# A change to a kernel

A Trainium2 kernel in raw Bass. Each change is traced through the code before it is run; then its result is given, and at the end why.

## The inputs

From the reference program:

~~~python
D_MODEL = 1024
BATCH = 1
SEQ = 512
DEPTH = 2
CTX_LEN = 256
GRID_W = 64
D_MIX = D_MODEL
W_ATTN = D_MIX // 4
W_FOURIER = D_MIX // 4
W_CONV = D_MIX // 4
W_POOL = D_MIX // 4
HEAD_DIM = 64
N_Q_HEADS = W_ATTN // HEAD_DIM
N_KV_HEADS = 2
Q_PER_KV = N_Q_HEADS // N_KV_HEADS
N_FOURIER_HEADS = 4
FOURIER_HEAD_DIM = W_FOURIER // N_FOURIER_HEADS
CONV_WIDTH = 31
POOL_WINDOWS = (2, 4, 8, 16)
POOL_GROUP = W_POOL // len(POOL_WINDOWS)
D_FF = -(-(8 * D_MODEL) // (3 * 256)) * 256
ROPE_THETA = 10000.0
Q_BLOCK = 128
EPS = 1e-6
ATTN_SCALE = HEAD_DIM ** -0.5
OFF_Q = 0
OFF_K = OFF_Q + N_Q_HEADS * HEAD_DIM
OFF_V = OFF_K + N_KV_HEADS * HEAD_DIM
OFF_F = OFF_V + N_KV_HEADS * HEAD_DIM
OFF_C = OFF_F + W_FOURIER
OFF_P = OFF_C + 2 * W_CONV
D_IN = OFF_P + W_POOL
RET_HEADS = 8
RET_DK = 64
RET_DV = 128
RET_CHUNK = 128
CONV_W = 1024
CONV_K = 3
MLA_HEADS = 8
MLA_NOPE = 128
MLA_ROPE = 64
MLA_DV = 128
Q_LORA = 384
KV_LORA = 256
ATTN_BLOCK = 128
ROPE_BASE = 10000.0
def setup_inputs(seed=0):
    out = dict(first_inputs(seed))
    for name, value in second_inputs(seed + 1).items():
        if name != "x":
            out[name + "_2"] = value
    return out
def setup_inputs(seed=0):
    import zlib
    import numpy as np
    out = dict(_drawn_inputs(seed))
    spreads = {}
    factors = {'g_norm1': 3.294,
     'q_norm_g': 8.0,
     'k_norm_g': 8.0,
     'conv_dw_b': 4.54,
     'conv_ln_g': 6.771,
     'conv_ln_b': 6.039,
     'pool_scale': 5.072,
     'post_norm_2': 3.716,
     'even_conv_b_2': 30.727,
     'ret_gn_2': 6.412,
     'q_a_norm_2': 8.0,
     'kv_a_norm_2': 4.925}
    for name, (base, spread) in spreads.items():
        noise = np.random.default_rng([zlib.crc32(name.encode()), seed]).standard_normal(out[name].shape)
        drawn = base * np.exp(spread * noise) if base else spread * noise
        out[name] = __import__('jax').numpy.asarray(drawn.astype(out[name].dtype))
    for name, factor in factors.items():
        out[name] = (out[name] * factor).astype(out[name].dtype)
    return out
~~~

## The kernel

This version passes the check below. Parts that the changes do not touch are left out, as marked.

~~~python
from contextlib import ExitStack
import numpy as np
import concourse.bass as bass
from concourse import mybir
F32 = mybir.dt.float32
F32R = mybir.dt.float32r
BF16 = mybir.dt.bfloat16
I32 = mybir.dt.int32
ALU = mybir.AluOpType
ACT = mybir.ActivationFunctionType
AX = mybir.AxisListType
P = 128
NX, NC = 512, 256
NT = NX + NC
DC = 8
QUARTER = (6, 5, 6, 5)
HID = max(QUARTER)
HN = 384
# ... lines 19 to 33 left out
        self.name, self.kc, self.n, self.j0, self.at = name, kc, n, j0, at
# ... lines 35 to 37 left out
    for name, kc, n in (
        [x for l in range(2) for x in (
            (f"win{l}", 8, 13), (f"wout{l}", 8, 8),
            *(x for q in range(4) for x in ((f"fin{l}{q}", 8, 2 * QUARTER[q]), (f"fout{l}{q}", QUARTER[q], 8))))]
        + [("eqk", 8, 8), ("ev", 8, 8), ("eg", 8, 8), ("eout0", 8, 8), ("econv", 8, 32), ("eout1", 8, 8),
           ("oin", 8, 6), ("ogate", 8, 8), ("oq", 3, 12), ("ok", 2, 8), ("ov", 2, 8), ("oout", 8, 8)]
# ... lines 44 to 48 left out
GEMMS = plan()
GEMM = {g.name: g for g in GEMMS}
# ... lines 51 to 59 left out
NTH = plain_count()
# ... lines 61 to 84 left out
BANK, RANK = bank_table()
# ... lines 86 to 117 left out
        before = mod_before(k)
# ... lines 119 to 133 left out
TWO_FIRST = ("win0", "fin00", "win1", "fin10", "oin")
THIRD = {GEMM[name].j0 + 2: name for name in TWO_FIRST}
def ring_order():
    panels = [("panel", j) for g in GEMMS for j in range(g.j0, g.j0 + g.n)]
# ... lines 138 to 140 left out
    cut = GEMM["wout0"].j0 + 2
# ... lines 142 to 173 left out
def wait(eng, sem, value):
    if value > 0:
        eng.wait_ge(sem, value)
# ... lines 177 to 228 left out
OPS, _at = {}, 0
for _name, _n in (("win0", 8), ("mix0", mix_ops(0)), ("fin00", 8), ("win1", 8), ("mix1", mix_ops(1)),
                  ("fin10", 8), ("eqk", 8), ("eg", 8), ("econv", 8), ("oin", 8), ("latent", 5), ("attn", 8), ("end", 0)):
    OPS[_name] = _at
    _at += _n
def build_program(nc, d):
    stack = ExitStack()
    with stack:
# ... lines 237 to 240 left out
        def sb(name, width, dt=F32):
            t = at(name, width, dt, top[0])
            top[0] += (width * 4 + 63) // 64 * 64
            return t
        X = sb("resid", DC * NT)[:, :].rearrange("p (c t) -> p c t", c=DC)
        scratch_hi = top[0]
        XH = sb("operand_hi", DC * NT, F32R)[:, :].rearrange("p (c t) -> p c t", c=DC)
        scratch_lo = top[0]
        XL = sb("operand_lo", DC * NT, F32R)[:, :].rearrange("p (c t) -> p c t", c=DC)
        ring = [sb(f"ring{s}", DC * P) for s in range(RING)]
        whi = [sb(f"whi{s}", DC * P, F32R) for s in range(2)]
        wlo = [sb(f"wlo{s}", DC * P, F32R) for s in range(2)]
        par = sb("par", NPAR)
        con = sb("con", NCON)
        cosT, sinT = sb("cosT", NX), sb("sinT", NX)
        rope_tables = top[0] - 2 * NX * 4
        afac = sb("afac", 32)
# ... lines 258 to 264 stand in the diff
        def pa(name):
            a, w = PAR[name]
            return par[:, a:a + w]
        def co(name):
            a, w = CON[name]
            return con[:, a:a + w]
# ... lines 271 to 274 left out
        projf = sb("proj", 6 * NT)
# ... lines 276 to 290 left out
        W = [sb(f"work{s}", NT) for s in range(8)]
# ... lines 292 to 318 left out
        UA = at("whole_first", 4 * NT, F32, region + 2 * NT * 4)[:, :].rearrange("p (c t) -> p c t", c=4)
        UB = at("whole_second", 4 * NT, F32, region + (HID + 2) * NT * 4)[:, :].rearrange("p (c t) -> p c t", c=4)
# ... lines 321 to 329 left out
        Y = at("layer_y", 8 * NX, F32, region + 16 * NX * 4)[:, :].rearrange("p (c t) -> p c t", c=8)
# ... lines 331 to 336 left out
        rB, r2B, cosR, sinR = (at(x, NX, F32, zone + 8 * NT * 4 + i * NX * 4) for i, x in enumerate(("root_rows", "root_squared", "cos_root", "sin_root")))
# ... lines 338 to 346 left out
        SG = sb("silu_gate", 8 * NX)[:, :].rearrange("p (c t) -> p c t", c=8)
        QR = X[:, :, NX:NT]
        kr = sb("k_rope", NX)
# ... lines 350 to 352 left out
        LQH, LQL = (at(f"latent_q_{x}", 3 * NX, F32R, region + 16 * NX * 4 + x_at * 4)[:, :].rearrange("p (c t) -> p c t", c=3)
# ... lines 354 to 356 left out
        LAT = at("latent", 5 * NX, F32, region + 8 * NX * 4)[:, :].rearrange("p (c t) -> p c t", c=5)
        WL = [at(f"work_latent{s}", NX, F32, region + s * NX * 4) for s in range(8)]
        WY = [at(f"work_out{s}", NX, F32, region + (8 + s) * NX * 4) for s in range(8)]
        gain = at("gain_rows", DC * P, F32, rope_tables)
# ... lines 361 to 376 left out
        F, S = ps("prod0", 1024), ps("prod1", 2048)
        G = [F, S[:, 0:1024]]
        M0, M1, MM = S[:, 1024:2048], ps("misc1", 512), ps("misc2", 512)
        UB4 = M0[:, 0:HN], M0[:, 512:512 + HN], M1[:, 0:HN], MM[:, 0:HN]
        def sem(name):
            return stack.enter_context(nc.semaphore(name))
        ring_landed = [sem(f"ring_landed{s}") for s in range(RING)]
        panel_done = sem("panel_done")
        bank_free = [sem("bank_free0"), sem("bank_free1")]
# ... lines 386 to 399 left out
        rope_landed, out_landed = sem("rope_landed"), sem("out_landed")
        sq_ready, sq_used, sd_ready, rs_ready = sem("sq_ready"), sem("sq_used"), sem("sd_ready"), sem("rs_ready")
        square_ready, square_added = sem("square_ready"), sem("square_added")
        t_ready, operand, operand_lo, odd_lo = sem("t_ready"), sem("operand"), sem("operand_lo"), sem("odd_lo")
        resid_ready = sem("resid_ready")
        conv_tick, dve_step, act_step = sem("conv_tick"), sem("dve_step"), sem("act_step")
        ft_ready, ft_copied, dft_landed, dft_used, fy_copied = (
            sem("ft_ready"), sem("ft_copied"), [sem(f"dft_landed{s}") for s in range(6)], sem("dft_used"), sem("fy_copied"))
        pair_scores, pair_negmax, pair_exp, pair_probs, pair_turned, pair_copied, pair_weighed = (
            sem("pair_scores"), sem("pair_negmax"), sem("pair_exp"), sem("pair_probs"), sem("pair_turned"), sem("pair_copied"),
            sem("pair_weighed"))
        mp_ready, rb_ready, turned, turn_copied = sem("mp_ready"), sem("rb_ready"), sem("turned"), sem("turn_copied")
        qk_normed, rot_ready, rope_done = sem("qk_normed"), sem("rot_ready"), sem("rope_done")
        scores_ready, negmax_ready, exp_done = sem("scores_ready"), sem("negmax_ready"), sem("exp_done")
        probs_ready, probsT_ready, probsT_copied, pv_done = (
            sem("probs_ready"), sem("probsT_ready"), sem("probsT_copied"), sem("pv_done"))
        ln_sum, ln_centered, ln_scaled, ln_act, pool_ready = (
            sem("ln_sum"), sem("ln_centered"), sem("ln_scaled"), sem("ln_act"), sem("pool_ready"))
# ... lines 418 to 424 stand in the diff
            sem("token_square"), sem("token_bias"), sem("token_root"), sem("token_out"))
        def landed(eng, what):
            r = PLACE[what]
            eng.wait_ge(ring_landed[r % RING], 16 * (r // RING + 1))
        def freed(eng, j):
            eng.wait_ge(bank_free[BANK[j]], RANK[j])
        def last(name):
# ... lines 432 to 437 stand in the diff
            return (M0[:, 512:1024], MM[:, 0:512])[a] if step == 1 else (F[:, 512:1024], S[:, 512:1024])[a]
        def token_bank(h, b):
            return ((F[:, 0:512], F[:, 512:1024], S[:, 0:512], S[:, 512:1024]), (M0[:, 0:512], M0[:, 512:1024], M1[:, 0:512], MM[:, 0:512]))[h][b]
        def token_resid(h, b):
            return X[:, 4 * h + b, 0:NX]
        block = stack.enter_context(nc.Block())
        @block.sync
        def _(sp):
            sp.dma_start(par[:, :], d["par"]).then_inc(par_landed, 16)
            for s in range(4):
                sp.dma_start(X[:, 2 * s:2 * s + 2, :], d["xt"][:, 2 * s:2 * s + 2, :]).then_inc(x_landed[s], 16)
# ... lines 449 to 529 left out
        def _(pool):
# ... lines 531 to 544 left out
            for g in GEMMS:
                for p in range(g.n):
# ... lines 547 to 555 left out
                    if g.name[:4] == "wout" and p == 0 or g.name == "fin00" and p == 0:
                        pool.wait_ge(lo_ready, NTH[j] - 1)
                    pool.wait_ge(hi_ready, NTH[j])
                    nc.gpsimd.tensor_tensor(wlo_of(j)[:, 0:w], ring[PLACE["panel", j] % RING][:, 0:w],
                                            whi_of(j)[:, 0:w].bitcast(F32), ALU.subtract).then_inc(lo_ready, 1)
        @block.tensor
        def _(pe):
            n = dict(sq=0, inst=0, rope=0, turn=0, added=0, direct=0, spread=0, fy=0)
            def panel(name, p, high, low, width, first, stop, order=range(DC), ready=None):
# ... lines 565 to 573 stand in the diff
                        ready(k)
                    passes = ((0, whi_of(j), high(k)), (1, whi_of(j), low(k)), (2, wlo_of(j), high(k)))
# ... lines 576 to 582 stand in the diff
            def big(name, high, low, width, ready=0, after=None, hidden=None, begin=0, panels=None):
                g = GEMM[name]
                def first_ready(k):
                    if name in MODULATED and k % 2:
                        pe.wait_ge(odd_lo, DC // 2 * MODULATED.index(name) + k // 2 + 1)
                    elif hidden is not None:
# ... lines 589 to 602 stand in the diff
            xh, xl = (lambda k: XH[:, k, :]), (lambda k: XL[:, k, :])
            def halves(q):
                a, b, c, d = UB4
                first, second = slice(0, HN), slice(HN, NT)
                steps = ((a, (XH[:, 0:4, first], XL[:, 0:4, first])), (c, (TH[1], TL[1])), (a, (TH[0], TL[0])),
                         (b, (XH[:, 4:8, first], XL[:, 4:8, first])), (a, (XH[:, 0:4, second], XL[:, 0:4, second])),
                         (d, (XH[:, 4:8, second], XL[:, 4:8, second])), (c, (TH[2], TL[2])))
                for u in units_of(q):
                    i0 = 7 * (u - units_of(q)[0])
                    for idx, (bank, (high, low)) in enumerate(steps):
# ... lines 613 to 618 left out
                        if idx == 0:
                            wait(pe, unit_copied, 3 * u)
# ... lines 621 to 634 left out
            def sum_squares(nchunks, width, sq_tiles, by_head=False, total=None, out=None, gap=0):
                out = MM if out is None else out
                h, nb = (2, width // P) if by_head else (1, width // P)
                sel = co("half") if by_head else ones[:, 0:1]
                wait(pe, sd_ready, n["inst"])
                if total is not None:
                    n["added"] += DC - 1
                    pe.wait_ge(square_added, n["added"])
                for c in range(nchunks):
                    if total is None:
                        n["direct"] += 1
                        pe.wait_ge(sq_ready, n["direct"])
                    square = sq_tiles[n["sq"] % 2] if total is None else total
                    for tb in range(nb):
                        t = tb * P + (gap if tb > 3 else 0)
                        mm = pe.matmul(out[:, h * tb:h * tb + h], square[:, t:t + P], sel,
                                       start=(c == 0 and tb == 0), stop=(c == nchunks - 1 and tb == nb - 1),
                                       skip_group_check=True)
                    mm.then_inc(sq_used, 1)
                    n["sq"] += 1
                n["inst"] += 1
# ... lines 656 to 658 left out
            def spread_roots(width, sq_tiles, free=None):
                pe.wait_ge(rs_ready, n["spread"] + 1)
                if free is not None:
                    free()
                r = sq_tiles[2 + n["spread"] % 2]
                for tb in range(width // P):
                    mm = pe.transpose(M0[:, tb * P:(tb + 1) * P], r[:, tb * P:(tb + 1) * P], ident)
                mm.then_inc(rb_ready, 1)
                n["spread"] += 1
            def rms(nchunks, width, sq_tiles, by_head=False, free=None, total=None):
                wait(pe, rope_done, n["rope"])
                wait(pe, ret_copied, 8 if n["rope"] > 8 else 0)
                keep_busy(4 if total is not None else 0)
                sum_squares(nchunks, width, sq_tiles, by_head, total)
                keep_busy(3)
                spread_roots(width, sq_tiles, free)
                keep_busy(5 if width == NX else 8)
# ... lines 676 to 752 left out
            def mixers(l):
# ... lines 754 to 770 left out
                def between(i, c):
                    for step in BETWEEN[l].get((i, c), []):
# ... lines 773 to 788 left out
                        elif kind == "dft":
                            _, s, a, tb = step
                            t0, tn = segs[s]
# ... lines 792 to 876 left out
                def wout(p, first, stop):
                    def ready(k):
# ... lines 879 to 954 left out
            for l in range(2):
# ... lines 956 to 969 left out
                big(f"win{l}", xh, xl, lambda p, l=l: win_width(l, p), ready=OPS[f"win{l}"], after=qk_norm, panels=12,
                    begin=0 if l else 2)
# ... lines 972 to 1035 left out
            def eg_after(p):
# ... lines 1037 to 1040 left out
                spread_roots(NX, W, lambda: pe.wait_ge(*((ret_normed, p) if p else (turn_copied, 10))))
                if p < 7:
                    sum_squares(1, NX, W)
            big("eqk", xh, xl, NX, ready=OPS["eqk"], after=eqk_after)
            big("ev", xh, xl, NX, after=ev_after)
            big("eg", xh, xl, NX, after=eg_after)
            big("eout0", lambda k: MH[:, k, :], lambda k: ML[:, k, :], NX, ready=OPS["eg"])
# ... lines 1048 to 1058 stand in the diff
                    spread_roots(NX, WL, lambda: pe.wait_ge(t_ready, 4 * DC + 8 + 8 + 3))
                elif p == 4:
                    freed(pe, GEMM["oin"].j0 + 5)
                    rotate(kr[:, 0:NX], co("perm2"))
            big("ogate", xh, xl, NX, after=latent_norm)
            def turn_resid(p):
                if p not in (1, 5):
                    return
                h = p // 4
                if h == 0:
                    pe.wait_ge(operand_lo, OPS["latent"] + 5)
                    pe.wait_ge(rope_done, n["rope"])
                    pe.wait_ge(sd_ready, n["inst"])
# ... lines 1072 to 1084 left out
            big("ov", lambda k: LKH[:, k, :], lambda k: LKL[:, k, :], NX,
                after=lambda p: turn_value("ov", GEMM["ov"].j0 + p - 1) if p else None)
# ... lines 1087 to 1090 left out
        def _(act):
# ... lines 1092 to 1098 left out
            def stage(name, evac=None, after=None, norm_follows=False, panels=None):
                g = GEMM[name]
                for p in panels or range(g.n):
                    j, b = g.j0 + p, BANK[g.j0 + p]
                    act.wait_ge(panel_done, NTH[j])
                    if evac is not None:
                        evac(p, G[b], bank_free[b])
                    if norm_follows and p >= g.n - 2:
                        after(p)
                        if p == g.n - 2:
                            high(j + 2)
                    else:
                        if j + 2 not in THIRD:
                            high(j + 2)
                        if after is not None:
                            after(p)
            def operand_sum(dst, src):
                nc.scalar.activation(dst, src, ACT.Copy).then_inc(t_hi, 1)
            def half_weights(q, i):
# ... lines 1118 to 1131 left out
                src = (gate[:, 0:512], value[:, 0:512], S2t[:, :], gate[:, 512:1024], S1t[:, :], gate[:, 512:1024], value[:, 512:1024])[idx]
                nc.scalar.activation(weight_slot(whi, q, i), src, ACT.Copy).then_inc(w_hi, 1)
            def halves(q):
# ... lines 1135 to 1137 left out
                free = max(i for i in range(count) if (i + (q > 0)) % 4 < 2)
# ... lines 1139 to 1142 left out
                for u in units_of(q):
                    i0 = 7 * (u - first)
                    for idx in range(7):
# ... lines 1146 to 1168 left out
                        elif idx == 3:
                            act.wait_ge(unit_sum, 4 * u + 1)
                            nc.scalar.activation(P1t[u % 2][:, :], P1t[u % 2][:, :], ACT.Silu).then_inc(unit_silu, 1)
                        elif idx == 5:
                            act.wait_ge(unit_sum, 4 * u + 3)
                            nc.scalar.activation(U4t[:, :], U4t[:, :], ACT.Silu).then_inc(unit_silu, 1)
# ... lines 1175 to 1177 left out
            def rms(sources, width, Wt, ready):
                for c, src in enumerate(sources):
                    ready(c)
                    wait(act, sq_used, n["sq"] - 1)
                    nc.scalar.activation(Wt[n["sq"] % 2][:, 0:width], src, ACT.Square).then_inc(sq_ready, 1)
                    n["sq"] += 1
            def square(c, src, width, tile, total, ready):
                ready(c)
                if c > 1:
                    act.wait_ge(square_added, n["added"])
# ... lines 1188 to 1195 stand in the diff
                wait(act, rs_ready, n["inst"] - 1)
                k, a = heads * width // P, 12 * (n["inst"] % 2)
                nc.scalar.activation(rootT[:, a:a + k], source[:, 0:k], ACT.Sqrt, bias=eps,
                                     scale=1.0 / dim).then_inc(sd_ready, 1)
                n["inst"] += 1
            def mod_copy(c):
                act.wait_ge(shift_used, c + 1)
                wait(act, mod_picked, c - 1)
                nc.scalar.activation(mod_rows[c % 2][:, :], (M1, MM)[c % 2][:, 0:256], ACT.Copy).then_inc(mod_copied, 1)
            def norm_mod(l, which, width):
                root(width, 1024, load=True)
# ... lines 1207 to 1245 left out
            def normed_high(dst, k, Wt):
                for c in range(k):
                    act.wait_ge(t_ready, n["t"] + 1)
                    n["t"] += 1
                    nc.scalar.activation(dst[:, c, 0:NX], Wt[6 + c % 2][:, 0:NX], ACT.Copy).then_inc(operand, 1)
# ... lines 1251 to 1257 left out
            def attention():
# ... lines 1259 to 1267 left out
                def copies(i):
                    hp, qb = units2[i]
                    for a in range(2):
# ... lines 1271 to 1273 left out
                        for kb in range(0, qb + 1, 2):
# ... lines 1275 to 1278 left out
                            src = M0[:, 512 * a + P * kb:512 * a + P * (kb + nb)]
# ... lines 1280 to 1300 left out
            def mixers(l, win_out):
# ... lines 1302 to 1304 left out
                def between(i, c):
                    for step in BETWEEN[l].get((i, c), []):
# ... lines 1307 to 1314 left out
                        elif kind == "dft" and step[3] in (3, 5):
                            _, s, a, _ = step
                            t0, tn = segs[s]
# ... lines 1318 to 1508 left out
            def eg_norm(p):
# ... lines 1510 to 1519 left out
                nc.scalar.activation(MH[:, p, :], W[6 + p % 2][:, 0:NX], ACT.Copy).then_inc(operand, 1)
            stage("eg", eg_out, eg_norm)
            stage("eout0")
            t0 = n["t"]
            def ce_out(p, src, free):
                if p % 4 == 3:
                    freed(act, GEMM["econv"].j0 + p)
                    nc.scalar.activation(ce_s[:, 0:NX], ce_s[:, 0:NX], ACT.Silu).then_inc(gate_silu, 1)
            def ce_high(p):
                if p % 4 == 3:
                    act.wait_ge(t_ready, t0 + p // 4 + 1)
                    nc.scalar.activation(MH[:, p // 4, :], ce_z[:, 0:NX], ACT.Copy).then_inc(operand, 1)
            stage("econv", ce_out, ce_high)
            n["t"] += 8
# ... lines 1534 to 1558 stand in the diff
                else:
                    nc.scalar.activation(QR[:, 2 * (p - 8):2 * (p - 8) + 2, :],
                                         src[:, 0:NX].rearrange("p (a t) -> p a t", a=2), ACT.Copy).then_inc(free, 1)
            act.wait_ge(operand_lo, OPS["latent"] + 5)
            def copy_resid(p):
                if p in (3, 7):
                    act.wait_ge(resid_turned, 4 * (p // 4) + 4)
                    for b in range(4):
                        nc.scalar.activation(token_resid(p // 4, b), token_bank(1, b)[:, 0:NX], ACT.Copy).then_inc(resid_copied, 1)
            stage("oq", oq_out, copy_resid)
            stage("ok", lambda p, src, free: nc.scalar.activation(KN[:, p, :], src[:, 0:NX], ACT.Copy).then_inc(free, 1))
            stage("ov", value_out("ov", vfD), lambda p: by_token(VO, p - 1) if p else None)
            by_token(VO, 7)
            act.wait_ge(rope_done, 21)
            act.dma_start(gain[:, :], d["gain"]).then_inc(gain_landed, 16)
# ... lines 1574 to 1584 left out
            for b in range(4):
# ... lines 1586 to 1588 left out
                nc.scalar.activation(stat[:, 12 + b:13 + b], stat[:, 4 + b:5 + b], ACT.Sqrt, bias=stat[:, 8 + b:9 + b],
                                     scale=1.0 / 1024).then_inc(token_root, 1)
        @block.vector
        def _(dve):
            n = dict(inst=0, step=0, rope=0, squared=0, added=0, spread=0, op=0, conv=0, tap=0)
            def link(ins):
                n["step"] += 1
                ins.then_inc(dve_step, 1)
                dve.wait_ge(dve_step, n["step"])
            def add_square(c, width, tile, total):
                n["squared"] += 1
                if c:
                    dve.wait_ge(square_ready, n["squared"])
# ... lines 1602 to 1613 stand in the diff
            def inverted(width):
                n["spread"] += 1
                dve.wait_ge(rb_ready, n["spread"])
                return M0[:, 0:width]
            def panel_low(j):
                w = KC_OF[j] * P
                dve.wait_ge(lo_ready, NTH[j] - 1)
                dve.wait_ge(hi_ready, NTH[j])
                nc.vector.tensor_tensor(wlo_of(j)[:, 0:w], ring[PLACE["panel", j] % RING][:, 0:w], whi_of(j)[:, 0:w].bitcast(F32),
                                        ALU.subtract).then_inc(lo_ready, 1)
            def invert(width, Wt):
                invert_roots(width, Wt)
                return inverted(width)
            def low_operand(dst, src, hi, scale=None):
                dve.wait_ge(operand, n["op"] + 1)
                if scale is None:
                    ins = nc.vector.tensor_tensor(dst, src, hi.bitcast(F32), ALU.subtract)
                else:
                    ins = nc.vector.scalar_tensor_tensor(dst, src, scale, hi.bitcast(F32), ALU.mult, ALU.subtract)
                ins.then_inc(operand_lo, 1)
                n["op"] += 1
# ... lines 1635 to 1641 left out
            def first_norm():
                def low(c):
                    dve.wait_ge(operand, c + 1)
                    for s, (t0, tn) in enumerate(SEGS):
                        ins = nc.vector.scalar_tensor_tensor(XL[:, c, t0:t0 + tn], W[4 + c % 4][:, t0:t0 + tn],
                                                             pa("mod0")[:, 2 * c + s:2 * c + s + 1],
                                                             XH[:, c, t0:t0 + tn].bitcast(F32), ALU.add, ALU.subtract)
                    ins.then_inc(operand_lo, 1)
                invert_roots(NT, W)
                for c in range(DC):
# ... lines 1652 to 1656 left out
                    for s, (t0, tn) in enumerate(SEGS):
                        ins = nc.vector.scalar_tensor_tensor(W[4 + c % 4][:, t0:t0 + tn], X[:, c, t0:t0 + tn],
# ... lines 1659 to 1666 left out
            def norm_mod(l, which, width):
# ... lines 1668 to 1671 left out
                def low(c):
                    dve.wait_ge(operand, ops + c + 1)
                    for s, (t0, tn) in enumerate(ws):
                        m = 2 * ((24 if which else 0) + c) + s
                        ins = nc.vector.scalar_tensor_tensor(XL[:, c, t0:t0 + tn], unsplit(name, c)[:, t0:t0 + tn],
                                                             pa(f"mod{l}")[:, m:m + 1],
                                                             XH[:, c, t0:t0 + tn].bitcast(F32), ALU.add, ALU.subtract)
                    ins.then_inc(operand_lo, 2)
                for c in range(DC):
# ... lines 1681 to 1684 left out
                    for s, (t0, tn) in enumerate(ws):
                        a = 16 * which + 8 * s + c
                        ins = nc.vector.scalar_tensor_tensor(unsplit(name, c)[:, t0:t0 + tn], X[:, c, t0:t0 + tn], afac[:, a:a + 1],
                                                             r[:, t0:t0 + tn], ALU.mult, ALU.mult)
                    ins.then_inc(t_ready, 1)
                    if c % 2:
# ... lines 1691 to 1697 stand in the diff
                            dve.wait_ge(operand_lo, n["op"])
                        nc.vector.scalar_tensor_tensor(Wt[6 + c % 2][:, 0:NX], sources[c], gain[:, c:c + 1], r,
# ... lines 1700 to 1711 stand in the diff
                n["rope"] += 1
                link(nc.vector.tensor_tensor(view(tmp), view(M1[:, 0:NX]), view(tables[0][:, :]), ALU.mult))
                link(nc.vector.tensor_tensor(chunk, chunk, view(tables[1][:, :]), ALU.mult))
                nc.vector.tensor_tensor(chunk, chunk, view(tmp), ALU.add).then_inc(rope_done, 1)
            def modulate(k, w, conditions=range(2)):
                wait(dve, mod_step, mods_done(k - 1) + conditions[0])
# ... lines 1718 to 1739 left out
            def modulation(l, which):
                m3 = pa(f"mod{l}").rearrange("p (m s) -> p m s", s=2)
                for s in range(2):
                    ins = nc.vector.scalar_tensor_tensor(afac[:, 16 * which + 8 * s:16 * which + 8 * s + 8],
# ... lines 1744 to 1746 left out
            def gated_add(name, l, segs, m0, after=None, squares=None, low=None):
                g = GEMM[name]
                for p in range(g.n):
# ... lines 1750 to 1757 left out
                    for s, (t0, tn) in enumerate(segs):
                        col = 2 * (m0 + p) + s
                        ins = nc.vector.scalar_tensor_tensor(X[:, p, t0:t0 + tn], G[b][:, t0:t0 + tn],
# ... lines 1761 to 1769 left out
            def operand_sums():
                dve.wait_ge(odd_lo, DC // 2)
                dve.wait_ge(whole_ready, DC // 2)
                A, B, one, two = UA, UB, slice(0, HN), slice(HN, NT)
# ... lines 1774 to 1798 left out
            def sum_low(q, i):
# ... lines 1800 to 1803 left out
                src = {1: A21, 2: S2t[:, :], 4: S1t[:, :], 5: A12}[idx]
# ... lines 1805 to 1859 left out
            def attention():
                def tops(i):
                    nk, s = P * (units2[i][1] + 1), 2 * (i % 4)
                    dve.wait_ge(scores_ready, i + 1)
                    for a in range(2):
                        diag = unit_bank(i, a)[:, nk - P:nk]
                        ins = nc.vector.tensor_tensor(diag, diag, co("mask"), ALU.add)
# ... lines 1867 to 1869 left out
                    link(ins)
                    nc.vector.tensor_scalar(stat[:, 8 + s:10 + s], stat[:, s:s + 2], -192.0 ** -0.5, None,
                                            ALU.mult).then_inc(negmax_ready, 1)
                def norms(i):
                    nk, s = P * (units2[i][1] + 1), 2 * (i % 4)
                    dve.wait_ge(exp_done, 2 * i + 2)
                    link(nc.vector.reciprocal(stat[:, 24 + s:26 + s], stat[:, 16 + s:18 + s]))
                    for a in range(2):
                        t = dprobs[2 * (i % 2) + a][:, 0:nk]
                        nc.vector.tensor_scalar(t, t, stat[:, 24 + s + a:25 + s + a], None, ALU.mult).then_inc(probs_ready, 1)
                def gate(hp):
# ... lines 1881 to 1886 stand in the diff
                        low_operand(XL[:, h, 0:NX], SG[:, h, :], XH[:, h, 0:NX])
                for i in range(2):
                    tops(i)
                for i in range(len(units2)):
                    norms(i)
                    if i + 2 < len(units2):
# ... lines 1893 to 1899 left out
            def mixers(l, beside, behind):
# ... lines 1901 to 1903 left out
                def between(i, c):
                    for step in BETWEEN[l].get((i, c), []):
                        kind = step[0]
                        if kind == "mean":
                            dve.wait_ge(ln_sum, l + 1)
                            for a in range(2):
                                ins = nc.vector.scalar_tensor_tensor(acc[:, a, 0:wide], F[:, 0:wide], -1.0 / 256, acc[:, a, 0:wide],
# ... lines 1911 to 1914 left out
                        elif kind == "spread":
                            inverted(width)
                            for a in range(2):
                                ins = nc.vector.tensor_tensor(acc[:, a, 0:wide], acc[:, a, 0:wide],
# ... lines 1919 to 1969 left out
            for l in range(2):
# ... lines 1971 to 1987 left out
                def conv_tap(c, tap, wide=ACC_W if l == 0 else NX, dwa=dwa, dwba=dwba, ticks=ticks):
# ... lines 1989 to 1991 left out
                    else:
                        dve.wait_ge(conv_tick, ticks[c])
                        ins = nc.vector.scalar_tensor_tensor(o, glu[:, c, tap:tap + wide], w, o, ALU.mult, ALU.add)
# ... lines 1995 to 2008 left out
                for c in range(2):
# ... lines 2010 to 2012 left out
                    for s, (t0, tn) in enumerate(segs):
                        ins = nc.vector.tensor_tensor(glu[:, c, GLU_AT[s]:GLU_AT[s] + tn], G[b][:, t0:t0 + tn],
# ... lines 2015 to 2042 left out
                def pooling(c, part, g=g, segs=segs):
# ... lines 2044 to 2058 left out
                    for s, (t0, tn) in enumerate(segs):
                        a = PP_AT[s]
                        for side, q in enumerate((a, a + tn - 8)):
                            tab = co("edge")[:, 16 * c + 8 * side:16 * c + 8 * side + 8]
                            ins = nc.vector.tensor_tensor(pB[:, q:q + 8], pB[:, q:q + 8], tab, ALU.mult)
                    link(ins)
                    for s, (t0, tn) in enumerate(segs):
                        a = PP_AT[s]
                        ins = nc.vector.scalar_tensor_tensor(pp[:, c, a:a + tn], pB[:, a:a + tn], co("invw")[:, c:c + 1],
# ... lines 2068 to 2095 left out
                for q in range(4):
# ... lines 2097 to 2130 left out
                    def gained_low(c):
                        low_operand(XL[:, c, 0:NX], X[:, c, 0:NX], XH[:, c, 0:NX], pa("pre")[:, c:c + 1])
                    gated_add(f"fout{l}{q}", l, segs, 40, beside_fout, (width, fsilu, fh) if q == 3 else None,
                              gained_low if (l, q) == (1, 3) else None)
                freed(dve, last(f"fout{l}3"))
                freed(dve, last(f"fout{l}3") - 1)
                if l == 0:
                    dve.wait_ge(mod_step, mods_done(MOD_NEXT - 1))
                    modulation(1, 0)
            root = rootT[:, 12 * (n["inst"] % 2):12 * (n["inst"] % 2) + 4]
# ... lines 2141 to 2147 stand in the diff
            link(nc.vector.tensor_tensor(cosR[:, :], cosT[:, :], rB[:, :], ALU.mult))
            for p in range(8):
                freed(dve, GEMM["eqk"].j0 + p)
                rope(QK[:, QK_ORDER[p], :], W[4][:, 0:NX], tables=(sinR, cosR))
            for pair in range(4):
                for step in range(3):
                    dve.wait_ge(ret_scores, 3 * pair + step + 1)
                    for a in range(2):
                        if step == 0:
                            dve.wait_ge(decay_landed[2 * (pair % 2) + a], 16 * (pair // 2 + 1))
                            wait(dve, ret_pv, 2 * pair - 1 + a)
                        for jb, c0, cn in RET_STEPS[step]:
                            o = c0 - RET_STEPS[step][0][1]
                            ins = nc.vector.scalar_tensor_tensor(scT[a][:, c0:c0 + cn], ret_bank(step, a)[:, o:o + cn], rcol[:, jb:jb + 1],
# ... lines 2162 to 2192 left out
            for p in range(g.n):
# ... lines 2194 to 2199 left out
                elif u == 1:
# ... lines 2201 to 2211 left out
                    nc.vector.tensor_tensor(ce_y[:, 0:NX], ce_y[:, 0:NX], rB[:, :], ALU.mult).then_inc(ce_tick, 1)
                elif u == 2:
                    dve.wait_ge(ce_tick, 4 * i + 4)
                    nc.vector.tensor_tensor(ce_c[:, 0:NX], G[b][:, 0:NX], ce_y[:, 0:NX], ALU.mult).then_inc(bank_free[b], 1)
                else:
                    nc.vector.tensor_tensor(ce_s[:, 0:NX], G[b][:, 0:NX], rB[:, :], ALU.mult).then_inc(bank_free[b], 1)
                    freed(dve, j - 1)
                    dve.wait_ge(gate_silu, 8 + i + 1)
                    nc.vector.tensor_tensor(ce_z[:, 0:NX], ce_c[:, 0:NX], ce_s[:, 0:NX], ALU.mult).then_inc(t_ready, 1)
                    low_operand(ML[:, i, :], ce_z[:, 0:NX], MH[:, i, :])
            g = GEMM["eout1"]
            freed(dve, last("eout0"))
            freed(dve, last("eout0") - 1)
            for p in range(8):
                j, b = g.j0 + p, BANK[g.j0 + p]
                dve.wait_ge(panel_done, NTH[j])
                nc.vector.tensor_tensor(Y[:, p, :], G[b][:, 0:NX], Y[:, p, :], ALU.add).then_inc(bank_free[b], 1)
# ... lines 2229 to 2240 stand in the diff
            attention()
            def token_gain(h, b):
                dve.wait_ge(token_square, 4 * h + b + 1)
                return nc.vector.tensor_tensor(WY[4 * h + b][:, :], token_bank(h, b)[:, 0:NX], gain[:, NX * h:NX * h + NX], ALU.mult)
            dve.wait_ge(gain_landed, 16)
            for b in range(4):
                token_gain(0, b)
            nc.vector.tensor_scalar(stat[:, 8:12], stat[:, 0:4], 1.0 / 1024, EPS, ALU.mult, ALU.add).then_inc(token_bias, 1)
            for b in range(4):
                link(token_gain(1, b))
# ... lines 2251 to 2260 left out
def panels(inp):
# ... lines 2262 to 2375 left out
def kernel(**inputs):
# ... lines 2377 to 2390 left out
    arrays = {
# ... lines 2392 to 2397 left out
        "gain": np.tile(np.asarray(inp["post_norm_2"])[1][None], (P, 1)), "small": small, "dftx": dx, "dftc": dc, "cosx": cosx, "sinx": sinx, "decay": decay_tables(),
# ... lines 2399 to 2409 left out
~~~

## The check

Each version is built for the chip and then run in the instruction-level simulator with its race detector on. The run must end, and the outputs must be finite and agree with the reference within bounds. A version can fail by a data race, a semaphore race, a deadlock, NaN or inf, wrong values, a read of memory that it has not written, or a refusal by the build. The simulator fills memory that was never written with NaN and refuses most reads of bytes that still belong to an earlier tile. The race detector takes semaphore waits and drains, with what follows from them, as order. Queue order serves between TensorE's matmuls and transposes, except in the row-tile case below; on another engine it does not order a compute instruction's write after an earlier compute instruction's read, whatever the distance. It also counts as data races, when nothing orders them, two engines on one PSUM bank and 32-partition quadrant, reads included; two matmuls from different row tiles of one tiling mode into one bank and quadrant; and two Pool instructions in which different Q7 cores both read or both write the same 16 partitions, the cores being counted from each operand's start partition. A wait on an engine's compute instruction covers its earlier compute instructions. Most reads of SBUF or PSUM bytes last written under another tensor's name are refused, padding included.

## Change 1, to the kernel above

~~~diff
--- before.py
+++ after.py
@@ -258,7 +258,7 @@
         stat = sb("stat", 32)
         rootT = sb("rootT", 24)
         scrap = sb("scrap", 1)
-        rcol = sb("root_col", 4)
+        rcol = sb("root_col", 16)
         top[0] += (scratch_hi - top[0]) % 512
         region = top[0]
         silu_c = at("silu_c", 2 * DC * P, F32, SBUF_END - 8 * DC * P)
@@ -418,7 +418,8 @@
         decay_landed, ret_scores, ret_masked, ret_pv, ret_copied, ret_normed = (
             [sem(f"decay_landed{s}") for s in range(4)], sem("ret_scores"), sem("ret_masked"), sem("ret_pv"), sem("ret_copied"), sem("ret_normed"))
         ce_tick, trig = sem("ce_tick"), sem("trig")
-        root_kept, gate_silu = sem("root_kept"), sem("gate_silu")
+        root_kept, gate_silu, latent_scaled = sem("root_kept"), sem("gate_silu"), sem("latent_scaled")
+        sums_before = {}
         resid_turned, resid_copied, gain_landed, token_done = (
             sem("resid_turned"), sem("resid_copied"), sem("gain_landed"), sem("token_done"))
         token_square, token_bias, token_root, token_out = (
@@ -432,6 +433,7 @@
             return GEMM[name].j0 + GEMM[name].n - 1
         def win_width(l, p):
             return NT if l == 0 or p in (6, 7, 8) else NX
+        BESIDE = GEMM["oin"].j0 + 2
         def unit_bank(i, a):
             return G[i % 2][:, NX * a:NX * a + NX]
         def ret_bank(step, a):
@@ -565,9 +567,10 @@
                 g = GEMM[name]
                 j = g.j0 + p
                 b = BANK[j]
+                out = F[:, NX:2 * NX] if j == BESIDE else G[b]
                 if first == 0:
                     pe.wait_ge(lo_ready, NTH[j])
-                    wait(pe, bank_free[b], RANK[j] - 1)
+                    wait(pe, bank_free[b], RANK[j] - (3 if j == BESIDE else 1))
                 for i in range(first, stop):
                     k = order[i]
                     if ready is not None:
@@ -576,7 +579,7 @@
                     segs = [s for s in SEGS if s[0] < width]
                     both = [(s, x) for s in segs for x in passes] if name[0] == "f" else [(s, x) for x in passes for s in segs]
                     for (t0, tn), (q, w, a) in both:
-                        mm = pe.matmul(G[b][:, t0:t0 + tn], w[:, k * P:(k + 1) * P], a[:, t0:t0 + tn],
+                        mm = pe.matmul(out[:, t0:t0 + tn], w[:, k * P:(k + 1) * P], a[:, t0:t0 + tn],
                                        start=(i == 0 and q == 0), stop=(i == g.kc - 1 and q == 2))
                 if stop == g.kc:
                     mm.then_inc(panel_done, 1)
@@ -589,14 +592,14 @@
                         pe.wait_ge(h_lo, hidden + k + 1)
                     else:
                         wait(pe, operand_lo, ready + k + 1)
-                two = name in TWO_FIRST and begin == 0
-                for i in range(g.kc + 1 if two else 0):
-                    for p in range(2):
+                two = (3 if name == "oin" else 2) if name in TWO_FIRST and begin == 0 else 0
+                for i in range(g.kc + two - 1 if two else 0):
+                    for p in range(two):
                         if 0 <= i - p < g.kc:
                             panel(name, p, high, low, width(p) if callable(width) else width, i - p, i - p + 1, ready=first_ready)
-                for p in range(2 if two and after is not None else 0):
+                for p in range(two if after is not None else 0):
                     after(p)
-                for p in range(2 if two else begin, g.n if panels is None else panels):
+                for p in range(two or begin, g.n if panels is None else panels):
                     panel(name, p, high, low, width(p) if callable(width) else width, 0, g.kc, ready=None if p else first_ready)
                     if after is not None:
                         after(p)
@@ -1048,11 +1051,18 @@
             big("econv", xh, xl, NX)
             big("eout1", lambda k: MH[:, k, :], lambda k: ML[:, k, :], NX, ready=OPS["econv"])
             rms(1, NX, W, total=W[1])
-            rms(DC, NX, W, free=lambda: pe.wait_ge(resid_ready, DC))
-            big("oin", xh, xl, NX, ready=OPS["oin"])
+            def oin_after(p):
+                if p == 4:
+                    sum_squares(1, NX, W, total=W[1])
+                elif p == 5:
+                    spread_roots(NX, W, lambda: pe.wait_ge(resid_ready, DC))
+            big("oin", xh, xl, NX, ready=OPS["oin"], after=oin_after)
             def latent_norm(p):
+                if p == 0:
+                    pe.wait_ge(root_kept, 2)
                 if p in (0, 2):
                     sum_squares(3 - p // 2, NX, WL)
+                    sums_before[p] = n["sq"]
                 elif p == 1:
                     spread_roots(NX, WL)
                 elif p == 3:
@@ -1188,8 +1198,9 @@
                 nc.scalar.activation((total if c == 0 else tile)[:, 0:width], src, ACT.Square).then_inc(square_ready, 1)
                 n["added"] += c > 0
                 n["sq"] += c == DC - 1
-            def root(width, dim, heads=1, source=None, load=False):
+            def root(width, dim, heads=1, source=None, load=False, scaled=0):
                 source = MM if source is None else source
+                wait(act, latent_scaled, scaled)
                 if load:
                     nc.scalar.activation(scrap[:, 0:1], eps, ACT.Sqrt)
                 act.wait_ge(sq_used, n["sq"])
@@ -1534,25 +1545,33 @@
             stage("eout1", None, lambda p: square(p, Y[:, p, :], NX, W[0], W[1], lambda c: freed(act, GEMM["eout1"].j0 + c)), True)
             root(NX, 1024, load=True)
             high(GEMM["oin"].j0 + 1)
-            rms([X[:, c, 0:NX] for c in range(DC)], NX, W, lambda c: act.wait_ge(resid_ready, c + 1))
-            root(NX, 1024)
             high(GEMM["oin"].j0 + 2)
-            normed_high(XH, DC, W)
+            for c in range(DC):
+                act.wait_ge(resid_ready, c + 1)
+                nc.scalar.activation(XH[:, c, 0:NX], X[:, c, 0:NX], ACT.Copy, scale=pa("pre")[:, DC + c:DC + c + 1]).then_inc(operand, 1)
             def oin_out(p, src, free):
-                nc.scalar.activation(LAT[:, p, :] if p < 5 else kr[:, 0:NX], src[:, 0:NX], ACT.Copy).then_inc(free, 1)
-            stage("oin", oin_out)
+                if p < 5:
+                    nc.scalar.activation(LAT[:, p, :], F[:, NX:2 * NX] if p == 2 else src[:, 0:NX], ACT.Copy).then_inc(free, 1)
+            def oin_square(p):
+                for c in range(2 * p, 2 * p + 2 if p < 4 else 0):
+                    square(c, X[:, c, 0:NX], NX, W[0], W[1], lambda c: None)
+                if p == 4:
+                    root(NX, 1024)
+            stage("oin", oin_out, oin_square)
             rms([LAT[:, c, :] for c in range(3)], NX, WL, lambda c: freed(act, GEMM["oin"].j0 + c))
             def latent_norm(p):
                 if p == 0:
-                    root(NX, 384)
+                    root(NX, 384, source=rcol[:, 12:16], scaled=1)
                     rms([LAT[:, c, :] for c in range(3, 5)], NX, WL, lambda c: freed(act, GEMM["oin"].j0 + 3 + c))
                 elif p == 2:
-                    root(NX, 256)
+                    root(NX, 256, source=rcol[:, 12:16], scaled=2)
                     normed_high(LQH, 3, WL)
                 elif p == 4:
                     normed_high(LKH, 2, WL)
-            stage("ogate", lambda p, src, free: nc.scalar.activation(SG[:, p, :], src[:, 0:NX], ACT.Silu).then_inc(free, 1),
-                  latent_norm)
+            def ogate_out(p, src, free):
+                freed(act, GEMM["ogate"].j0 + p)
+                nc.scalar.activation(SG[:, p, :], SG[:, p, :], ACT.Silu).then_inc(gate_silu, 1)
+            stage("ogate", ogate_out, latent_norm)
             def oq_out(p, src, free):
                 if p < 8:
                     nc.scalar.activation(QN[:, p, :], src[:, 0:NX], ACT.Copy).then_inc(free, 1)
@@ -1602,12 +1621,14 @@
                     wait(dve, square_added, n["added"])
                     nc.vector.tensor_tensor(total[:, 0:width], total[:, 0:width], tile[:, 0:width], ALU.add).then_inc(square_added, 1)
                     n["added"] += 1
-            def invert_roots(width, Wt, heads=1):
+            def invert_roots(width, Wt, heads=1, times=None):
                 dve.wait_ge(sd_ready, n["inst"] + 1)
                 k, a = heads * width // P, 12 * (n["inst"] % 2)
                 r = rootT[:, a:a + k]
                 wait(dve, rb_ready, n["inst"] - 1)
                 link(nc.vector.reciprocal(r, r))
+                if times is not None:
+                    link(nc.vector.tensor_tensor(r, r, times, ALU.mult))
                 nc.vector.tensor_copy(Wt[2 + n["inst"] % 2][:, 0:width].rearrange("p (k f) -> p k f", k=k),
                                       r.unsqueeze(2).broadcast_to([P, k, P // heads])).then_inc(rs_ready, 1)
                 n["inst"] += 1
@@ -1691,7 +1712,7 @@
                         low(c - 1)
                 n["op"] += DC
             def norm_plain(sources, gain, Wt, high, low):
-                r = invert(NX, Wt)
+                r = inverted(NX)
                 for c in range(len(sources) + 1):
                     if c < len(sources):
                         if c >= 2:
@@ -1700,12 +1721,18 @@
                                                        ALU.mult, ALU.mult).then_inc(t_ready, 1)
                     if c:
                         low_operand(low[:, c - 1, 0:NX], Wt[6 + (c - 1) % 2][:, 0:NX], high[:, c - 1, 0:NX])
-            def norm_post(Yt, gain, Wt):
+            def norm_post(Yt, gain, Wt, low):
                 r = invert(NX, Wt)
                 for c in range(DC):
                     t = Wt[4 + c % 2][:, 0:NX]
                     link(nc.vector.scalar_tensor_tensor(t, Yt[:, c, :], gain[:, c:c + 1], r, ALU.mult, ALU.mult))
                     nc.vector.tensor_tensor(X[:, c, 0:NX], X[:, c, 0:NX], t, ALU.add).then_inc(resid_ready, 1)
+                    if c:
+                        low(c - 1)
+                low(DC - 1)
+            def latent_scale(p):
+                dve.wait_ge(sq_used, sums_before[p])
+                nc.vector.tensor_tensor(rcol[:, 12:16], MM[:, 0:4], rcol[:, 8:12], ALU.mult).then_inc(latent_scaled, 1)
             def rope(chunk, tmp, three=False, tables=(sinT, cosT)):
                 view = (lambda a: a.rearrange("p (a t) -> p a t", a=2)) if three else (lambda a: a)
                 dve.wait_ge(rot_ready, n["rope"] + 1)
@@ -1881,6 +1908,7 @@
                     for a in range(2):
                         h = 2 * hp + a
                         dve.wait_ge(pv_done, h + 1)
+                        dve.wait_ge(gate_silu, 16 + h + 1)
                         nc.vector.tensor_tensor(SG[:, h, :], (M1, MM)[a][:, 0:NX], SG[:, h, :], ALU.mult).then_inc(gated, 1)
                 def lows(hp):
                     for h in (2 * hp, 2 * hp + 1):
@@ -2141,7 +2169,7 @@
             r = invert(NX, W)
             nc.vector.tensor_copy(rB[:, :], r).then_inc(root_kept, 1)
             dve.wait_ge(root_kept, 1)
-            nc.vector.tensor_copy(rcol[:, :], root)
+            nc.vector.tensor_copy(rcol[:, 0:4], root)
             nc.vector.tensor_tensor(r2B[:, :], rB[:, :], rB[:, :], ALU.mult)
             dve.wait_ge(act_step, 2)
             nc.vector.tensor_tensor(sinR[:, :], sinT[:, :], rB[:, :], ALU.mult)
@@ -2229,12 +2257,36 @@
                 add_square(p, NX, W[0], W[1])
             freed(dve, last("eout1"))
             freed(dve, last("eout1") - 1)
-            norm_post(Y, pa("post")[:, 0:8], W)
-            dve.wait_ge(resid_ready, 8)
-            norm_plain([X[:, c, 0:NX] for c in range(DC)], pa("pre")[:, 8:16], W, XH, XL)
+            norm_post(Y, pa("post")[:, 0:8], W,
+                      lambda c: low_operand(XL[:, c, 0:NX], X[:, c, 0:NX], XH[:, c, 0:NX], pa("pre")[:, DC + c:DC + c + 1]))
+            for c in range(DC):
+                add_square(c, NX, W[0], W[1])
+            root = rootT[:, 12 * (n["inst"] % 2):12 * (n["inst"] % 2) + 4]
+            r = invert(NX, W)
+            nc.vector.tensor_copy(rB[:, :], r).then_inc(root_kept, 1)
+            nc.vector.tensor_copy(rcol[:, 4:8], root)
+            link(nc.vector.tensor_tensor(rcol[:, 8:12], root, root, ALU.mult))
+            dve.wait_ge(root_kept, 2)
+            def rooted(dst, j):
+                dve.wait_ge(panel_done, NTH[j])
+                nc.vector.tensor_tensor(dst, G[BANK[j]][:, 0:NX], rB[:, :], ALU.mult).then_inc(bank_free[BANK[j]], 1)
+            def gate_rooted(*panels):
+                for p in panels:
+                    rooted(SG[:, p, :], GEMM["ogate"].j0 + p)
+            rooted(kr[:, 0:NX], GEMM["oin"].j0 + 5)
+            gate_rooted(0)
+            latent_scale(0)
+            invert_roots(NX, WL, times=rcol[:, 4:8])
+            gate_rooted(1)
             norm_plain([LAT[:, c, :] for c in range(3)], pa("qa"), WL, LQH, LQL)
+            gate_rooted(2)
+            latent_scale(2)
+            invert_roots(NX, WL, times=rcol[:, 4:8])
+            gate_rooted(3)
             norm_plain([LAT[:, c, :] for c in range(3, 5)], pa("kva"), WL, LKH, LKL)
+            gate_rooted(4)
             rope(kr[:, 0:NX], dprobs[2][:, 0:NX])
+            gate_rooted(5, 6, 7)
             for c in range(4):
                 freed(dve, GEMM["oq"].j0 + 8 + c)
                 rope(QR[:, 2 * c:2 * c + 2, :], dprobs[2][:, 0:NX], True)
~~~

### Trace

1. Hunks in order.
 - `rcol` grows from 4 to 16 columns.
 - New semaphore `latent_scaled` and dict `sums_before`.
 - `BESIDE` is oin panel 2. Its output moves to `F[:, NX:2 * NX]` and its bank wait becomes `RANK[j] - 3`.
 - `big` interleaves three panels for oin.
 - PE: the second `rms` becomes `oin_after`; `latent_norm` gains a `root_kept` wait and records `sums_before`.
 - ACT: `root` gains a `scaled` wait. XH is X times the gain, with no root. Squares of X run beside oin, `oin_out` skips panel 5, the latent roots read `rcol[:, 12:16]`, and ogate is silu'd in place on SG after `freed`.
 - DVE: `invert_roots` gains `times`, `norm_plain` now calls only `inverted`, and `norm_post` takes `low`. New are `latent_scale`, `rooted` and `gate_rooted`. `gate` waits on `gate_silu`, and the DVE tail is reordered.

2. `rcol`: 4 fp32 are 16 bytes and 16 are 64. `sb` rounds both up to 64 bytes, so nothing moves. The retention copy now writes `rcol[:, 0:4]`, and its readers use `rcol[:, jb:jb + 1]`. Columns 4:8 and 8:12 are written before `latent_scale` reads 8:12; the `link` on the 8:12 product also covers the 4:8 copy. Closed.

3. BESIDE: does the weaker wait let panel 2 overwrite live PSUM? F has 1024 fp32 columns, two 2 KiB banks, and NX-wide panels use columns 0:512. PE has already waited for the previous holder before panel 0. The upper half was last named in `ret_bank`, much earlier. ACT reads `F[:, NX:2 * NX]` for p == 2 after `panel_done`. The printed lines close this; `bank_table` itself is left out.

4. Three panels at once: i runs 0..9. Panel 2 starts at i = 2 and waits `lo_ready` at `NTH[j0 + 2]` before panel 0 ends at i = 7. This needs a third slot for both weight halves. The old `high(GEMM["oin"].j0 + 2)` came before the operands existed, so the high half has its own slot. The low half's slot stands in left-out lines, so nothing is concluded about it.

5. XH and XL: for chunk c, DVE increments `resid_ready`, ACT copies with `scale=pa("pre")[...]` and increments `operand`, and the DVE `low_operand` waits `operand` at `n["op"] + 1`. `norm_post` calls `low(c - 1)` only after producing chunk c, and ACT needs only c. Eight operands match `OPS["oin"]` to `OPS["latent"]` = 8. The old readers of XH were done, because `panel_done` of eout1 had been waited for. Closed.

6. oin roots: ACT squares pairs at p = 0..3, eight in all, matched by the DVE `add_square` loop. PE sums at p = 4 and ACT roots at p = 4. PE's `spread_roots` at p = 5 waits for `rs_ready`. DVE then writes rB, increments `root_kept` to 2, and scales kr from oin panel 5. ACT never waits for panel 5's scaling within oin (`if p < 5`). Closed.

7. Does the latent part interlock? DVE order as printed:
 - `gate_rooted(0)`
 - `latent_scale(0)`, giving `latent_scaled` = 1
 - `invert_roots`
 - `gate_rooted(1)`
 - `norm_plain` over LAT 0..2 into LQL
 - `gate_rooted(2)`
 - `latent_scale(2)`, giving `latent_scaled` = 2

 ACT order in `stage("ogate", ogate_out, latent_norm)`:
 - p = 0: wait `panel_done`, then `freed(ogate 0)`, silu, `root(..., scaled=1)`, two squares
 - p = 1: `freed(ogate 1)`, silu
 - p = 2: `freed(ogate 2)`, silu, `root(..., scaled=2)`, `normed_high(LQH, 3, WL)`

8. First trips. At p = 0 DVE frees the panel before `latent_scale(0)`. PE's `after(0)` sums three squares, ACT having issued the first two before the stage and the third after the first `sq_used`. DVE scales MM, ACT roots, and DVE inverts. At p = 1 PE spreads the root and DVE frees panel 1. Both trips proceed.

9. At the third trip DVE enters `norm_plain`. For c = 0 it writes WL[6] and increments `t_ready`. For c = 1 it may write WL[7], then it runs `low_operand(low[:, 0, ...])`, whose first line is `dve.wait_ge(operand, n["op"] + 1)`. The operand count equals `n["op"]` after oin's eight, so one more increment is required. The only ACT instruction that gives it is the first copy in `normed_high(LQH, 3, WL)`, at p == 2.

10. Can ACT reach that copy? Before it, `ogate_out(2)` executes `freed(act, GEMM["ogate"].j0 + 2)`. The `bank_free` increment for that panel comes only from `rooted(SG[:, 2, :], ...)` in `gate_rooted(2)`, which stands after `norm_plain` on DVE. ACT waits for DVE's later instruction while DVE waits for ACT's later instruction.

11. Might an earlier increment satisfy either wait? `freed` waits for `RANK[j]`, the count that includes panel 2's own release. Panel 4 of ogate cannot supply it, since PE waits `RANK - 1` before writing that bank and DVE would release it later still. The old ogate evacuation was done by ACT itself with `.then_inc(free, 1)`, so it had no such dependence. `operand` is fed by ACT's in-order queue alone (the Trainium skill's ScalarE and queue statements give strict FIFO). The cycle stands.

12. A second cycle lies behind it. Even past `freed`, ACT's `root(NX, 256, ..., scaled=2)` waits for `latent_scaled` = 2. That comes from `latent_scale(2)`, again after `norm_plain` on DVE, while `normed_high(LQH)` stands behind this root on ACT. Either cycle alone suffices.

13. Remaining places.
 - PE's `spread_roots` at p == 3 still waits `t_ready` at `4 * DC + 8 + 8 + 3`, while oin no longer gives its eight increments. Whether the count still reaches that value depends on left-out lines in the eg part.
 - `gate` waiting `gate_silu` at `16 + h + 1` matches 8 + 8 earlier counts and one per ogate panel.
 - MM reuse is ordered: `sum_squares` waits `sd_ready`, which now follows `latent_scaled`.

14. Ranking: the ACT/DVE cycle at ogate panel 2 holds on every schedule, since both queues are in program order. No certain race or bad read was found before it. The dependence on a third low-weight slot is unseen. The forecast is that the run stops making progress in the ogate stage: ACT on the release of panel 2, DVE on the ninth operand, and PE soon behind them.

Verdict before the run: it deadlocks (chance of passing: 3 in 100).

### Result

The version deadlocked.

~~~text
DeadlockException: Deadlock detected!
simulate(): machine quiescent with 25 timeline(s) still parked — deadlock:
  core 0 I-1002: parked on SemWait { wait: SyncWait { sync_type: semaphore, id: 132, ant_name: Some("lo_ready"), wait_mode: sem_ge_imm, wait_value: Some(237), wait_reg: None }, receive_overhead_ns: 0 }
  core 0 I-12336: parked on SemWait { wait: SyncWait { sync_type: semaphore, id: 162, ant_name: Some("rs_ready"), wait_mode: sem_ge_imm, wait_value: Some(27), wait_reg: None }, receive_overhead_ns: 12 }
  core 0 I-15948: parked on SemWait { wait: SyncWait { sync_type: semaphore, id: 105, ant_name: Some("bank_free0"), wait_mode: sem_ge_imm, wait_value: Some(119), wait_reg: None }, receive_overhead_ns: 8 }
  core 0 I-1656: parked on SemWait { wait: SyncWait { sync_type: semaphore, id: 131, ant_name: Some("hi_ready"), wait_mode: sem_ge_imm, wait_value: Some(237), wait_reg: None }, receive_overhead_ns: 35 }
[cut]
~~~

## Why change 1 failed

Another version passed the same check. Against the failing version:

~~~diff
--- before.py
+++ after.py
@@ -1563,10 +1563,11 @@
                 if p == 0:
                     root(NX, 384, source=rcol[:, 12:16], scaled=1)
                     rms([LAT[:, c, :] for c in range(3, 5)], NX, WL, lambda c: freed(act, GEMM["oin"].j0 + 3 + c))
+                elif p == 1:
+                    normed_high(LQH, 3, WL)
                 elif p == 2:
                     root(NX, 256, source=rcol[:, 12:16], scaled=2)
-                    normed_high(LQH, 3, WL)
-                elif p == 4:
+                elif p == 3:
                     normed_high(LKH, 2, WL)
             def ogate_out(p, src, free):
                 freed(act, GEMM["ogate"].j0 + p)
~~~

At ogate panel 2, ACT first runs `ogate_out`, which begins with `freed(act, GEMM["ogate"].j0 + p)`. Only `gate_rooted(2)` on DVE gives that release, and it stands after `norm_plain` into LQL. That call's first `low_operand` waits for `operand`, whose next increment is the first copy of `normed_high(LQH, 3, WL)`. The failing version puts this copy at p == 2, behind the `freed`. Each engine waits for a later instruction of the other.

The message fits: `bank_free0` >= 119 is likely ACT's wait for panel 2. `rs_ready` >= 27 is likely PE in `spread_roots` after panel 3, and the waits for 237 likely belong to the weights of the next panel, whose high half ACT never copied. DVE's `operand` wait is not in the printed part.

The repair moves the LQH copies to p == 1, ahead of both `freed` for panel 2 and the root with `scaled=2`. It moves the LKH copies from p == 4 to p == 3, because `gate_rooted(4)` likewise follows the `norm_plain` into LKL. This is a cure.

In the kernel before the change, ACT evacuated ogate itself with `.then_inc(free, 1)`. The deciding rule comes from the code plus the Trainium skill's strict FIFO queues for ScalarE and VectorE, so a chip would hang too (not run).

The trace in hindsight. The forecast was right, by the real cause. Steps 9 and 10 decided it. Step 12's second cycle, `scaled=2` behind `norm_plain`, is real and absent from the passing version.

The trace missed a third: LKH copies at p == 4 wait behind `freed` for panel 4, which `gate_rooted(4)` gives only after the LKL `norm_plain`. Moving the LQH copies alone would have met it (not run).

Steps 3, 4 and 13 left doubts resting on omitted lines: the bank table, the third low-weight slot, and `t_ready` at `4 * DC + 8 + 8 + 3`, which is 51. The passing version keeps all three, so none stops or fails the simulator run.

To carry over. When a PSUM evacuation moves from ACT to DVE and ACT then waits for its release, list both engines' orders panel by panel, and check that every ACT copy a DVE step needs stands before ACT's wait for any release that DVE issues after that step.
